# A change to a kernel

A Trainium2 kernel in Tile. Each change is traced through the code before it is run; then its result is given, and at the end why.

## The inputs

From the reference program:

~~~python
D_MODEL = 1024
BATCH = 1
SEQ = 512
DEPTH = 2
ATTN_HEADS_PER_GROUP = 8
ATTN_HEAD_DIM = 128
ATTN_WINDOWS = (128, 512, 2048)
ATTN_DILATIONS = (1, 4, 16)
N_ATTN_GROUPS = 3
ATTN_BLOCK = 128
ROPE_THETA = 500000.0
ROPE_DIM = ATTN_HEAD_DIM // 4
ATTN_QKV_WIDTH = N_ATTN_GROUPS * 3 * ATTN_HEADS_PER_GROUP * ATTN_HEAD_DIM
ATTN_OUT_WIDTH = ATTN_HEADS_PER_GROUP * ATTN_HEAD_DIM
SSM_EXPAND = 2
SSM_D_INNER = SSM_EXPAND * D_MODEL
SSM_HEAD_DIM = 64
SSM_HEADS = SSM_D_INNER // SSM_HEAD_DIM
SSM_STATE = 128
SSM_GROUPS = 8
SSM_CONV = 4
SSM_CHUNK = 128
SSM_CONV_DIM = SSM_D_INNER + 2 * SSM_GROUPS * SSM_STATE
SSM_IN_WIDTH = SSM_D_INNER + SSM_CONV_DIM + SSM_HEADS
D_FF = 2816
FFN_CONV = 3
NORM_EPS = 1e-5
kernel_name = "hybrid_dilated_attn_mamba2_convffn"
_drawn_inputs = setup_inputs
def setup_inputs(seed: int = 0) -> dict:
    key = jax.random.key(seed)
    ks = jax.random.split(key, 20)
    n_attn = (DEPTH + 1) // 2
    n_ssm = DEPTH // 2
    f32 = jnp.float32
    def nrm(k, shape, scale):
        return jax.random.normal(k, shape, dtype=f32) * scale
    u = jax.random.uniform(ks[7], (n_ssm, SSM_HEADS), dtype=f32)
    dt0 = jnp.exp(u * (math.log(0.1) - math.log(0.001)) + math.log(0.001))
    dt0 = jnp.maximum(dt0, 1e-4)
    dt_bias = dt0 + jnp.log(-jnp.expm1(-dt0))
    a_log = jnp.log(jax.random.uniform(ks[8], (n_ssm, SSM_HEADS), dtype=f32, minval=1.0, maxval=16.0))
    return {
        "x": nrm(ks[0], (BATCH, SEQ, D_MODEL), 1.0),
        "mix_norm_w": 1.0 + nrm(ks[1], (DEPTH, D_MODEL), 0.02),
        "attn_w_qkv": nrm(ks[2], (n_attn, D_MODEL, ATTN_QKV_WIDTH), D_MODEL ** -0.5),
        "attn_w_o": nrm(ks[3], (n_attn, ATTN_OUT_WIDTH, D_MODEL), ATTN_OUT_WIDTH ** -0.5),
        "ssm_w_in": nrm(ks[4], (n_ssm, D_MODEL, SSM_IN_WIDTH), D_MODEL ** -0.5),
        "ssm_conv_w": nrm(ks[5], (n_ssm, SSM_CONV, SSM_CONV_DIM), SSM_CONV ** -0.5),
        "ssm_conv_b": nrm(ks[6], (n_ssm, SSM_CONV_DIM), 0.01),
        "ssm_dt_bias": dt_bias,
        "ssm_a_log": a_log,
        "ssm_d": 1.0 + nrm(ks[9], (n_ssm, SSM_HEADS), 0.1),
        "ssm_norm_w": 1.0 + nrm(ks[10], (n_ssm, SSM_D_INNER), 0.02),
        "ssm_w_out": nrm(ks[11], (n_ssm, SSM_D_INNER, D_MODEL), SSM_D_INNER ** -0.5),
        "ffn_norm_w": 1.0 + nrm(ks[12], (DEPTH, D_MODEL), 0.02),
        "ffn_w_up": nrm(ks[13], (DEPTH, D_MODEL, 2 * D_FF), D_MODEL ** -0.5),
        "ffn_conv_w": nrm(ks[14], (DEPTH, FFN_CONV, 2 * D_FF), FFN_CONV ** -0.5),
        "ffn_conv_b": nrm(ks[15], (DEPTH, 2 * D_FF), 0.01),
        "ffn_w_down": nrm(ks[16], (DEPTH, D_FF, D_MODEL), D_FF ** -0.5),
        "final_norm_w": 1.0 + nrm(ks[17], (D_MODEL,), 0.02),
    }
def setup_inputs(seed=0):
    import zlib
    import numpy as np
    out = dict(_drawn_inputs(seed))
    spreads = {}
    factors = {'ssm_conv_b': 5.482, 'ssm_norm_w': 4.131, 'ffn_conv_b': 5.106, 'final_norm_w': 2.876}
    for name, (base, spread) in spreads.items():
        noise = np.random.default_rng([zlib.crc32(name.encode()), seed]).standard_normal(out[name].shape)
        drawn = base * np.exp(spread * noise) if base else spread * noise
        out[name] = __import__('jax').numpy.asarray(drawn.astype(out[name].dtype))
    for name, factor in factors.items():
        out[name] = (out[name] * factor).astype(out[name].dtype)
    return out
~~~

## The kernel

This version passes the check below.

~~~python
import math
from contextlib import ExitStack
import numpy as np
import concourse.bass as bass
import concourse.tile as tile
from concourse import mybir
from concourse._compat import with_exitstack
F32 = mybir.dt.float32
F32R = mybir.dt.float32r
AF = mybir.ActivationFunctionType
ALU = mybir.AluOpType
P = 128
S = 512
D = 1024
KD = D // P
DFF = 2816
NFF = DFF // P
NH = 8
NG = 3
DIL = 4
HD = 128
ROPE = 32
THETA = 500000.0
NSH = 32
NSG = 8
NCH = S // P
EPS = 1e-5
NEG = -1e30
FF_PARTS = ((0, 8), (8, 8), (16, 6))
SSD_PARTS = ((0, 2), (2, 2), (4, 2), (6, 1), (7, 1))
WSO_AT = (0, 4, 8, 12, 14)
C_MIX = 0
C_FFN = C_MIX + 2 * KD
C_FIN = C_FFN + 2 * KD
C_GN = C_FIN + KD
C_SCW = C_GN + 16
C_SCB = C_SCW + 32 * 4
C_FCW = C_SCB + 32
C_FCB = C_FCW + 2 * 44 * 3
C_DSK = C_FCB + 2 * 44
C_DTB = C_DSK + 16
C_ALG = C_DTB + NSH
C_END = C_ALG + NSH
SWAP = [(i + 16) % 32 for i in range(32)]
@with_exitstack
def trunk(ctx: ExitStack, tc: tile.TileContext, A, out):
    nc = tc.nc
    V, SC, G, T = nc.vector, nc.scalar, nc.gpsimd, nc.tensor
    dma = nc.sync.dma_start
    cp = ctx.enter_context(tc.tile_pool(name="cp", bufs=1))
    wr = ctx.enter_context(tc.tile_pool(name="wr", bufs=4))
    wh = ctx.enter_context(tc.tile_pool(name="wh", bufs=4))
    k2 = ctx.enter_context(tc.tile_pool(name="k2", bufs=46))
    sm = ctx.enter_context(tc.tile_pool(name="sm", bufs=4))
    ps = ctx.enter_context(tc.tile_pool(name="ps", bufs=3, space=bass.MemoryType.PSUM))
    att = tc.tile_pool(name="att", bufs=2)
    s3 = att.__enter__()
    def mm_bank(name):
        return ps.tile([P, 512], F32, tag="mm", name=name, bufs=3)
    def aux_bank(name):
        return ps.tile([P, 512], F32, tag="aux", name=name, bufs=3)
    def two_banks(name):
        return ps.tile([P, 1024], F32, tag="S", name=name, bufs=1)
    def t2(name, dtype=F32):
        return k2.tile([P, 512], dtype, tag="t", name=name)
    par = cp.tile([P, C_END], F32, tag="par", name="par")
    ident = cp.tile([P, P], F32, tag="ident", name="ident")
    tri = cp.tile([P, P], F32, tag="tri", name="tri")
    sel_f = cp.tile([64, NSH], F32, tag="self", name="sel_f")
    sel = cp.tile([64, NSH], F32R, tag="sel", name="sel")
    ones = cp.tile([P, P], F32, tag="ones", name="ones")
    mhalf = cp.tile([P, 4], F32, tag="mhalf", name="mhalf")
    xh = [cp.tile([P, S], F32R, tag=f"xh{k}", name=f"xh{k}") for k in range(KD)]
    xl = [cp.tile([P, S], F32R, tag=f"xl{k}", name=f"xl{k}") for k in range(KD)]
    rbc = cp.tile([P, S], F32, tag="rbc", name="rbc")
    rcol = cp.tile([P, 4], F32, tag="rcol", name="rcol")
    dma(par, A["par"])
    V.memset(ones, 1.0)
    V.memset(mhalf, -0.5)
    def col(c):
        return par[:, c : c + 1]
    def load_unit(src, name, n=1024):
        raw = wr.tile([P, 1024], F32, tag="raw", name=f"raw_{name}")
        dma(raw[:, :n], src)
        hi = wh.tile([P, 1024], F32R, tag="hi", name=f"hi_{name}")
        lo = wh.tile([P, 1024], F32R, tag="lo", name=f"lo_{name}")
        SC.copy(hi[:, :n], raw[:, :n])
        V.tensor_tensor(lo[:, :n], raw[:, :n], hi.bitcast(F32)[:, :n], op=ALU.subtract)
        return hi, lo
    def mm3(dst, hi, lo, at, rh, rl, first, last):
        w_h = hi[:, at * P : (at + 1) * P]
        w_l = lo[:, at * P : (at + 1) * P]
        T.matmul(dst, w_h, rh, start=first, stop=False)
        T.matmul(dst, w_h, rl, start=False, stop=False)
        T.matmul(dst, w_l, rh, start=False, stop=last)
    def project(unit, name):
        hi, lo = unit
        t = mm_bank(name)
        for k in range(KD):
            mm3(t, hi, lo, k, xh[k], xl[k], k == 0, k == KD - 1)
        return t
    def prep(k, src, c_w, ssum):
        SC.activation(xh[k], src, AF.Copy, scale=col(c_w + k))
        V.scalar_tensor_tensor(
            xl[k], src, col(c_w + k), xh[k].bitcast(F32), op0=ALU.mult, op1=ALU.subtract
        )
        square(k, src, ssum)
    def square(k, src, ssum):
        if k == 0:
            SC.activation(ssum, src, AF.Square)
        else:
            sq = t2("sq")
            SC.activation(sq, src, AF.Square)
            G.tensor_tensor(ssum, ssum, sq, op=ALU.add)
    def inv_rms(ssum, n, r):
        p = aux_bank("ss")
        for j in range(4):
            T.matmul(p[:, j : j + 1], ssum[:, j * P : (j + 1) * P], ones[:, 0:1], start=True, stop=True)
        ms = sm.tile([P, 4], F32, tag="ms", name="ms")
        V.tensor_scalar(ms, p[:, 0:4], 1.0 / n, EPS, op0=ALU.mult, op1=ALU.add)
        G.tensor_tensor(r, ms, mhalf, op=ALU.pow)
    def along_free(r, name):
        p = aux_bank(name)
        for j in range(4):
            T.matmul(
                p[:, j * P : (j + 1) * P], r[:, j : j + 1].to_broadcast([P, P]), ident,
                start=True, stop=True,
            )
        return p
    def token_scale(ssum):
        inv_rms(ssum, D, rcol)
        p = along_free(rcol, "rb")
        SC.copy(rbc, p)
    ssum = t2("ssum")
    for k in range(KD):
        xp = t2(f"xp{k}")
        dma(xp, A["xp"][k])
        prep(k, xp, C_MIX, ssum)
    dma(ident, A["ident"])
    cr = t2("cr")
    sr = t2("sr")
    dma(cr, A["ropec"])
    dma(sr[0:ROPE, :], A["ropes"])
    masks = []
    for r in range(DIL):
        mk = s3.tile([P, 768], F32, tag="mask", name=f"mask{r}", bufs=4)
        dma(mk, A["mask"][r])
        masks.append(mk)
    token_scale(ssum)
    V.tensor_tensor(cr, cr, rbc, op=ALU.mult)
    V.tensor_tensor(sr[0:ROPE, :], sr[0:ROPE, :], rbc[0:ROPE, :], op=ALU.mult)
    dma(tri, A["tri"])
    dma(sel_f, A["sel"])
    V.tensor_copy(sel, sel_f)
    scale = HD ** -0.5
    oh, ol = [], []
    for h in range(NH):
        q, kk, vt = [], [], []
        for g in range(NG):
            for c, dst in ((0, q), (1, kk)):
                n = f"qk{h}{g}{c}"
                p = project(load_unit(A["wqkv"][(h * NG + g) * 3 + c], n), n)
                t = t2(n)
                V.tensor_tensor(t, p, cr, op=ALU.mult)
                rot = t2("rot" + n)
                V.stream_shuffle(rot[0:ROPE, :], p[0:ROPE, :], SWAP)
                G.tensor_tensor(rot[0:ROPE, :], rot[0:ROPE, :], sr[0:ROPE, :], op=ALU.mult)
                G.tensor_tensor(t[0:ROPE, :], t[0:ROPE, :], rot[0:ROPE, :], op=ALU.add)
                dst.append(t)
            n = f"v{h}{g}"
            p = project(load_unit(A["wqkv"][(h * NG + g) * 3 + 2], n), n)
            t = t2("vT" + n)
            V.tensor_tensor(t, p, rbc, op=ALU.mult)
            pv = aux_bank("pv")
            for j in range(4):
                T.transpose(pv[:, j * P : (j + 1) * P], t[:, j * P : (j + 1) * P], ident)
            vv = t2(n)
            SC.copy(vv, pv)
            vt.append(vv)
        po = aux_bank(f"po{h}")
        for r in range(DIL):
            rs = slice(r * P, (r + 1) * P)
            sc = two_banks("sc")
            T.matmul(sc[:, 0:512], q[0][:, rs], kk[0], start=True, stop=True)
            T.matmul(sc[:, 512:640], q[1][:, rs], kk[1][:, rs], start=True, stop=True)
            T.matmul(sc[:, 640:768], q[2][:, rs], kk[2][:, rs], start=True, stop=True)
            pr = s3.tile([P, 768], F32, tag="pr", name="pr", bufs=2)
            st = sm.tile([P, 4], F32, tag="st", name="st")
            V.tensor_tensor_reduce(
                out=pr, in0=sc[:, 0:768], in1=masks[r], scale=1.0, scalar=NEG * 2,
                op0=ALU.add, op1=ALU.max, accum_out=st[:, 0:1],
            )
            V.tensor_scalar(st[:, 1:2], st[:, 0:1], -scale, None, op0=ALU.mult)
            SC.activation(pr, pr, AF.Exp, bias=st[:, 1:2], scale=scale, accum_out=st[:, 2:3])
            V.reciprocal(st[:, 3:4], st[:, 2:3])
            V.tensor_scalar(pr, pr, st[:, 3:4], None, op0=ALU.mult)
            pt = s3.tile([P, 768], F32, tag="pt", name="pt", bufs=2)
            for a, n in ((0, 4), (4, 2)):
                pp = aux_bank("pp")
                for b in range(n):
                    T.transpose(pp[:, b * P : (b + 1) * P], pr[:, (a + b) * P : (a + b + 1) * P], ident)
                SC.copy(pt[:, a * P : (a + n) * P], pp[:, : n * P])
            for b in range(6):
                v = vt[0][:, b * P : (b + 1) * P] if b < 4 else vt[b - 3][:, rs]
                T.matmul(po[:, rs], v, pt[:, b * P : (b + 1) * P], start=b == 0, stop=b == 5)
        o_h, o_l = t2(f"oh{h}", F32R), t2(f"ol{h}", F32R)
        SC.copy(o_h, po)
        V.tensor_tensor(o_l, po, o_h.bitcast(F32), op=ALU.subtract)
        oh.append(o_h)
        ol.append(o_l)
    att.__exit__(None, None, None)
    lp = ctx.enter_context(tc.tile_pool(name="lp", bufs=1, reuse_waits="tile"))
    xr = [lp.tile([P, S], F32, tag=f"xr{k}", name=f"xr{k}") for k in range(KD)]
    for k in range(KD):
        dma(xr[k], A["xt"][k])
    def natural(ap):
        return ap.rearrange("p (l r) -> p r l", r=DIL)
    ssum = t2("ssum1")
    for m in range(KD):
        hi, lo = load_unit(A["wo"][m], f"wo{m}")
        p = mm_bank(f"wo{m}")
        for h in range(NH):
            mm3(p, hi, lo, h, oh[h], ol[h], h == 0, h == NH - 1)
        V.tensor_tensor(
            natural(xr[m]), natural(xr[m]), p.rearrange("p (r l) -> p r l", r=DIL), op=ALU.add
        )
        prep(m, xr[m], C_FFN, ssum)
    token_scale(ssum)
    def conv(dst, src, c_w, c_b, taps):
        SC.activation(dst, src, AF.Identity, bias=col(c_b), scale=col(c_w + taps - 1))
        for j in range(1, taps):
            V.scalar_tensor_tensor(
                dst[:, j:], src[:, : S - j], col(c_w + taps - 1 - j), dst[:, j:],
                op0=ALU.mult, op1=ALU.add,
            )
    def ffn(layer, done):
        for part, (c0, cn) in enumerate(FF_PARTS):
            gh, gl = [], []
            for c in range(c0, c0 + cn):
                ab = []
                for gu in range(2):
                    i = 2 * c + gu
                    n = f"u{layer}_{i}"
                    p = project(load_unit(A["wup"][layer * 44 + i], n), n)
                    us = t2("us" + n)
                    V.tensor_tensor(us, p, rbc, op=ALU.mult)
                    a = t2("a" + n)
                    conv(a, us, C_FCW + (layer * 44 + i) * 3, C_FCB + layer * 44 + i, 3)
                    ab.append(a)
                SC.activation(ab[0], ab[0], AF.Silu)
                G.tensor_tensor(ab[1], ab[0], ab[1], op=ALU.mult)
                g_h, g_l = t2(f"gh{c}", F32R), t2(f"gl{c}", F32R)
                SC.copy(g_h, ab[1])
                G.tensor_tensor(g_l, ab[1], g_h.bitcast(F32), op=ALU.subtract)
                gh.append(g_h)
                gl.append(g_l)
            for m in range(KD):
                n = cn * P
                i = (layer * len(FF_PARTS) + part) * KD + m
                hi, lo = load_unit(A["wdn"][i][:, :n], f"wd{i}", n)
                p = mm_bank(f"wd{i}")
                for c in range(cn):
                    mm3(p, hi, lo, c, gh[c], gl[c], c == 0, c == cn - 1)
                V.tensor_tensor(xr[m], xr[m], p, op=ALU.add)
                if part == len(FF_PARTS) - 1:
                    done(m)
    ssum_a = t2("ssum2")
    ffn(0, lambda m: prep(m, xr[m], C_MIX + KD, ssum_a))
    token_scale(ssum_a)
    def b3(ap, n):
        return ap.unsqueeze(3).to_broadcast([ap.shape[0], ap.shape[1], ap.shape[2], n])
    p = project(load_unit(A["wdt"], "wdt"), "wdt")
    draw = t2("draw")
    V.tensor_tensor(draw[0:NSH, :], p[0:NSH, :], rbc[0:NSH, :], op=ALU.mult)
    pd = aux_bank("pd")
    for j in range(NCH):
        T.transpose(pd[:, j * NSH : (j + 1) * NSH], draw[0:NSH, j * P : (j + 1) * P], ident[0:NSH, 0:NSH])
    c3 = lambda ap: ap.rearrange("p (c h) -> p c h", c=NCH)
    def cst(name):
        return lp.tile([P, P], F32, tag=name, name=name)
    z, e, s1, sq1, po1, dtt, adt = (cst(n) for n in ("z", "e", "s1", "sq1", "po1", "dtt", "adt"))
    acs, dec, cdec, alg = (cst(n) for n in ("acs", "dec", "cdec", "alg"))
    V.tensor_tensor(
        c3(z), c3(pd[:, 0:P]), par[:, C_DTB : C_DTB + NSH].unsqueeze(1).to_broadcast([P, NCH, NSH]),
        op=ALU.add,
    )
    V.scalar_tensor_tensor(e, z, -1.0, z, op0=ALU.mult, op1=ALU.max)
    SC.activation(e, e, AF.Exp, scale=-1.0)
    V.tensor_scalar(s1, e, 2.0, None, op0=ALU.add)
    V.reciprocal(s1, s1)
    V.tensor_tensor(s1, s1, e, op=ALU.mult)
    V.tensor_tensor(sq1, s1, s1, op=ALU.mult)
    V.tensor_scalar(po1, sq1, 1.0 / 17, None, op0=ALU.mult)
    for i in range(7, 0, -1):
        V.scalar_tensor_tensor(po1, po1, 1.0 / (2 * i + 1), sq1, op0=ALU.add, op1=ALU.mult)
    V.scalar_tensor_tensor(po1, po1, 1.0, s1, op0=ALU.add, op1=ALU.mult)
    V.tensor_scalar(z, z, 0.0, None, op0=ALU.max)
    V.scalar_tensor_tensor(dtt, po1, 2.0, z, op0=ALU.mult, op1=ALU.add)
    SC.activation(alg[:, 0:NSH], par[:, C_ALG : C_ALG + NSH], AF.Exp)
    V.scalar_tensor_tensor(
        c3(adt), c3(dtt), -1.0, alg[:, 0:NSH].unsqueeze(1).to_broadcast([P, NCH, NSH]),
        op0=ALU.mult, op1=ALU.mult,
    )
    pa = aux_bank("pa")
    T.matmul(pa[:, 0:P], tri, adt, start=True, stop=True)
    T.matmul(pa[:, P : 2 * P], ones, adt, start=True, stop=True)
    V.tensor_copy(acs, pa[:, 0:P])
    V.tensor_tensor(dec, pa[:, P : 2 * P], acs, op=ALU.subtract)
    SC.activation(dec, dec, AF.Exp)
    SC.activation(cdec, pa[:, P : 2 * P], AF.Exp)
    pr_ = aux_bank("prow")
    ad2 = lp.tile([P, NCH, 64], F32, tag="ad2", name="ad2")
    V.tensor_copy(ad2[:, :, 0:NSH], c3(adt))
    V.tensor_copy(ad2[:, :, NSH:64], c3(adt))
    for c in range(NCH):
        T.matmul(pr_[0:64, c * P : (c + 1) * P], ad2[:, c, :], tri, start=True, stop=True)
    ar = lp.tile([64, S], F32R, tag="ar", name="ar")
    arh = t2("arh", F32R)
    V.tensor_copy(arh[0:64, :], pr_[0:64, :])
    V.tensor_copy(ar[0:32, :], arh.bitcast(F32)[0:32, :])
    V.tensor_tensor(ar[32:64, :], pr_[32:64, :], arh.bitcast(F32)[32:64, :], op=ALU.subtract)
    dt3, dec3, cd3 = c3(dtt), c3(dec), c3(cdec)
    def ssm_tile(i, c_conv, name):
        p = project(load_unit(A["win"][i], name), name)
        us = t2("us" + name)
        V.tensor_tensor(us, p, rbc, op=ALU.mult)
        if c_conv is None:
            SC.activation(us, us, AF.Silu)
            return us
        a = t2("a" + name)
        conv(a, us, C_SCW + c_conv * 4, C_SCB + c_conv, 4)
        SC.activation(a, a, AF.Silu)
        return a
    def project_group(g, d):
        i = 6 * g
        return [
            lambda: d.update(x0=ssm_tile(i, 2 * g, f"xs{g}0")),
            lambda: d.update(b=ssm_tile(i + 2, 16 + g, f"b{g}")),
            lambda: d.update(c=ssm_tile(i + 3, 24 + g, f"c{g}")),
            lambda: d.update(x1=ssm_tile(i + 1, 2 * g + 1, f"xs{g}1")),
            lambda: d.update(z0=ssm_tile(i + 4, None, f"z{g}0")),
            lambda: d.update(z1=ssm_tile(i + 5, None, f"z{g}1")),
        ]
    two = lambda ap: ap.rearrange("p (h e) -> p h e", h=2)
    v4 = lambda ap, n=NCH: ap.rearrange("p (c h e) -> p c h e", c=n, h=2)
    def scan_group(g, d, ys):
        bt, ct, xs, zs = d["b"], d["c"], (d["x0"], d["x1"]), (d["z0"], d["z1"])
        heads = [slice(4 * g + 2 * x, 4 * g + 2 * x + 2) for x in range(2)]
        xdt, xdd, prev, ee, lm = [], [], [], [], []
        def by_token(x):
            px = aux_bank("px")
            for c in range(NCH):
                T.transpose(px[:, c * P : (c + 1) * P], xs[x][:, c * P : (c + 1) * P], ident)
            t, u = t2("xdt"), t2("xdd")
            V.tensor_tensor(v4(t), v4(px), b3(dt3[:, :, heads[x]], 64), op=ALU.mult)
            V.tensor_tensor(
                v4(u[:, 0:384], 3), v4(t[:, 0:384], 3), b3(dec3[:, 0:3, heads[x]], 64), op=ALU.mult
            )
            xdt.append(t)
            xdd.append(u)
        def states(x):
            pst = aux_bank("pst")
            for c in range(3):
                cs = slice(c * P, (c + 1) * P)
                T.matmul(pst[:, cs], btok[:, cs], xdd[x][:, cs], start=True, stop=True)
            t = t2("prev")
            SC.copy(t[:, 0:P], pst[:, 0:P])
            for c in range(1, 3):
                now, was = slice(c * P, (c + 1) * P), slice((c - 1) * P, c * P)
                V.tensor_tensor(
                    two(t[:, now]), two(t[:, was]),
                    cd3[:, c, heads[x]].unsqueeze(2).to_broadcast([P, 2, 64]), op=ALU.mult,
                )
                V.tensor_tensor(t[:, now], t[:, now], pst[:, now], op=ALU.add)
            prev.append(t)
        def decays(x):
            e_ = t2("ee")
            for hp in range(2):
                h = heads[x].start + hp
                pab = aux_bank("pab")
                T.matmul(pab, sel[:, h : h + 1].to_broadcast([64, P]), ar, start=True, stop=True)
                t = t2("lm")
                for c in range(NCH):
                    cs = slice(c * P, (c + 1) * P)
                    V.tensor_scalar(
                        t[:, cs], pab[:, cs], acs[:, c * NSH + h : c * NSH + h + 1], 0.0,
                        op0=ALU.subtract, op1=ALU.min,
                    )
                half = slice(hp * 64, (hp + 1) * 64)
                SC.activation(e_[half, P:512], pab[half, P:512], AF.Exp)
                SC.activation(t, t, AF.Exp)
                G.tensor_tensor(t, t, cb, op=ALU.mult)
                lm.append(t)
            ee.append(e_)
        def outputs(x):
            py = two_banks("py")
            for c in range(1, NCH):
                T.matmul(
                    py[:, 512 + c * P : 512 + (c + 1) * P], prev[x][:, (c - 1) * P : c * P],
                    ct[:, c * P : (c + 1) * P], start=True, stop=True,
                )
            for hp in range(2):
                for c in range(NCH):
                    cs = slice(c * P, (c + 1) * P)
                    T.matmul(
                        py[hp * 64 : (hp + 1) * 64, cs],
                        xdt[x][:, c * P + hp * 64 : c * P + (hp + 1) * 64], lm[2 * x + hp][:, cs],
                        start=True, stop=True,
                    )
            yt = t2("yt")
            V.tensor_tensor(ee[x][:, P:512], ee[x][:, P:512], py[:, 512 + P : 1024], op=ALU.mult)
            V.scalar_tensor_tensor(
                yt, xs[x], col(C_DSK + 2 * g + x), py[:, 0:512], op0=ALU.mult, op1=ALU.add
            )
            G.tensor_tensor(yt[:, P:512], yt[:, P:512], ee[x][:, P:512], op=ALU.add)
            G.tensor_tensor(yt, yt, zs[x], op=ALU.mult)
            sq = t2("gsq")
            SC.activation(sq, yt, AF.Square)
            return yt, sq
        by_token(0)
        pb = aux_bank("pb")
        for c in range(3):
            T.transpose(pb[:, c * P : (c + 1) * P], bt[:, c * P : (c + 1) * P], ident)
        btok = t2("btok")
        SC.copy(btok[:, 0:384], pb[:, 0:384])
        pc = aux_bank("pc")
        for c in range(NCH):
            cs = slice(c * P, (c + 1) * P)
            T.matmul(pc[:, cs], bt[:, cs], ct[:, cs], start=True, stop=True)
        cb = t2("cb")
        V.tensor_tensor(
            cb.rearrange("p (c i) -> p c i", c=NCH), pc.rearrange("p (c i) -> p c i", c=NCH),
            tri.unsqueeze(1).to_broadcast([P, NCH, P]), op=ALU.mult,
        )
        yield
        decays(0)
        states(0)
        by_token(1)
        yield
        y0, sq0 = outputs(0)
        decays(1)
        states(1)
        yield
        y1, sq1 = outputs(1)
        G.tensor_tensor(sq0, sq0, sq1, op=ALU.add)
        yield
        rg = sm.tile([P, 4], F32, tag="rg", name="rg")
        inv_rms(sq0, 2 * P, rg)
        yield
        prg = along_free(rg, "prg")
        for x, y in enumerate((y0, y1)):
            V.scalar_tensor_tensor(y, y, col(C_GN + 2 * g + x), prg, op0=ALU.mult, op1=ALU.mult)
            y_h, y_l = t2(f"yh{g}{x}", F32R), t2(f"yl{g}{x}", F32R)
            SC.copy(y_h, y)
            V.tensor_tensor(y_l, y, y_h.bitcast(F32), op=ALU.subtract)
            ys.append((y_h, y_l))
    ssum_b = t2("ssum3")
    def write_part(part, ys):
        g0, gn = SSD_PARTS[part]
        kn = 2 * gn
        mu = 8 // kn
        steps = []
        for i in range(KD // mu):
            unit = {}
            def load(unit=unit, i=i):
                n = f"wso{part}{i}"
                unit["w"] = load_unit(A["wso"][WSO_AT[part] + i], n)
            for m2 in range(mu):
                def step(unit=unit, i=i, m2=m2, load=load):
                    if m2 == 0:
                        load()
                    hi, lo = unit["w"]
                    m = mu * i + m2
                    p = mm_bank(f"wso{part}{m}")
                    for c in range(kn):
                        y_h, y_l = ys[2 * g0 + c]
                        mm3(p, hi, lo, m2 * kn + c, y_h, y_l, c == 0, c == kn - 1)
                    V.tensor_tensor(xr[m], xr[m], p, op=ALU.add)
                    if part == len(SSD_PARTS) - 1:
                        prep(m, xr[m], C_FFN + KD, ssum_b)
                steps.append(step)
        return steps
    ys = []
    tiles = [{} for _ in range(NSG)]
    for f in project_group(0, tiles[0]):
        f()
    waiting = []
    for g in range(NSG):
        ahead = project_group(g + 1, tiles[g + 1]) if g + 1 < NSG else []
        fill = []
        n = max(len(ahead), 1)
        share = -(-len(waiting) // n)
        for i in range(n):
            fill.append((ahead[i : i + 1], waiting[i * share : (i + 1) * share]))
        waiting = []
        core = scan_group(g, tiles[g], ys)
        live = True
        for a, w in fill:
            if live:
                live = next(core, StopIteration) is not StopIteration
            for f in a + w:
                f()
        for _ in core:
            pass
        for part, (g0, gn) in enumerate(SSD_PARTS):
            if g == g0 + gn - 1:
                waiting += write_part(part, ys)
    for f in waiting:
        f()
    token_scale(ssum_b)
    ssum_c = t2("ssum4")
    ffn(1, lambda m: square(m, xr[m], ssum_c))
    token_scale(ssum_c)
    for k in range(KD):
        ot = t2("ot")
        V.scalar_tensor_tensor(ot, xr[k], col(C_FIN + k), rbc, op0=ALU.mult, op1=ALU.mult)
        dma(out[k], ot)
def _constants():
    f = np.float32
    t = (np.arange(S).reshape(P, DIL).T).reshape(-1)
    half = ROPE // 2
    inv = (f(THETA) ** (-np.arange(0, ROPE, 2, dtype=f) / f(ROPE))).astype(f)
    ang = (t.astype(f)[:, None] * inv[None, :]).astype(f)
    c, s = np.cos(ang).T.astype(f), np.sin(ang).T.astype(f)
    ropec = np.ones((P, S), f)
    ropec[:half], ropec[half:ROPE] = c, c
    ropes = np.concatenate([-s, s], 0).astype(f)
    mask = np.full((DIL, P, 768), NEG, f)
    l = np.arange(P)
    for r in range(DIL):
        d = (l * DIL + r)[:, None] - t[None, :]
        mask[r, :, 0:512][(d >= 0) & (d <= 128)] = 0
    d = l[:, None] - l[None, :]
    mask[:, :, 512:640][:, (d >= 0)] = 0
    mask[:, :, 640:768][:, (d >= 0) & (d % 4 == 0)] = 0
    tri = (l[:, None] <= l[None, :]).astype(f)
    sel = np.tile(np.eye(NSH, dtype=f), (2, 1))
    return {
        "ropec": ropec, "ropes": ropes, "mask": mask, "ident": np.eye(P, dtype=f),
        "tri": tri, "sel": sel,
    }
def _cols(a):
    return np.asarray(a).reshape(-1, P).T
def _layout(i):
    a = {k: np.asarray(v) for k, v in i.items()}
    f = np.float32
    xt = a["x"].reshape(S, D).T
    xp = xt.reshape(D, P, DIL).transpose(0, 2, 1).reshape(KD, P, S)
    w = {"xt": xt.reshape(KD, P, S), "xp": xp}
    w["wqkv"] = (
        a["attn_w_qkv"][0].reshape(KD, P, NG, 3, NH, HD).transpose(4, 2, 3, 1, 0, 5).reshape(72, P, D)
    )
    w["wo"] = a["attn_w_o"][0].reshape(NH, P, KD, P).transpose(2, 1, 0, 3).reshape(KD, P, D)
    w["wup"] = (
        a["ffn_w_up"].reshape(2, KD, P, 2, NFF, P).transpose(0, 4, 3, 2, 1, 5).reshape(88, P, D)
    )
    dn = a["ffn_w_down"].reshape(2, NFF, P, KD, P)
    wdn = np.zeros((2, len(FF_PARTS), KD, P, 8, P), f)
    for part, (c0, cn) in enumerate(FF_PARTS):
        wdn[:, part, :, :, :cn] = dn[:, c0 : c0 + cn].transpose(0, 3, 2, 1, 4)
    w["wdn"] = wdn.reshape(-1, P, 1024)
    win = a["ssm_w_in"][0]
    tiles = win[:, : 48 * P].reshape(KD, P, 48, P).transpose(2, 1, 0, 3).reshape(48, P, D)
    order = []
    for g in range(NSG):
        order += [16 + 2 * g, 17 + 2 * g, 32 + g, 40 + g, 2 * g, 2 * g + 1]
    w["win"] = tiles[order]
    wdt = np.zeros((KD, P, P), f)
    wdt[:, :, :NSH] = win[:, 48 * P :].reshape(KD, P, NSH)
    w["wdt"] = wdt.transpose(1, 0, 2).reshape(P, D)
    wo = a["ssm_w_out"][0].reshape(NSG, 2, P, KD, P)
    units = []
    for g0, gn in SSD_PARTS:
        kn = 2 * gn
        t = wo[g0 : g0 + gn].reshape(kn, P, kn * KD // 8, 8 // kn, P)
        units.append(t.transpose(2, 1, 3, 0, 4).reshape(-1, P, D))
    w["wso"] = np.concatenate(units, 0)
    par = np.zeros((P, C_END), f)
    par[:, C_MIX:C_FFN] = _cols(a["mix_norm_w"])
    par[:, C_FFN:C_FIN] = _cols(a["ffn_norm_w"])
    par[:, C_FIN:C_GN] = _cols(a["final_norm_w"])
    par[:, C_GN:C_SCW] = _cols(a["ssm_norm_w"])
    par[:, C_SCW:C_SCB] = a["ssm_conv_w"][0].reshape(4, 32, P).transpose(2, 1, 0).reshape(P, -1)
    par[:, C_SCB:C_FCW] = _cols(a["ssm_conv_b"])
    fo = lambda t: t.reshape(t.shape[:-1] + (2, NFF, P))
    par[:, C_FCW:C_FCB] = fo(a["ffn_conv_w"]).transpose(4, 0, 3, 2, 1).reshape(P, -1)
    par[:, C_FCB:C_DSK] = fo(a["ffn_conv_b"]).transpose(3, 0, 2, 1).reshape(P, -1)
    par[:, C_DSK:C_DTB] = _cols(np.repeat(a["ssm_d"][0], 64))
    par[:, C_DTB:C_ALG] = a["ssm_dt_bias"]
    par[:, C_ALG:C_END] = a["ssm_a_log"]
    w["par"] = par
    return w
def kernel(**inputs):
    import concourse.bacc as bacc
    from concourse.bass_utils import run_bass_kernel_spmd
    arrays = {**_layout(inputs), **_constants()}
    nc = bacc.Bacc("TRN2", target_bir_lowering=False, num_devices=1)
    feed, aps = {}, {}
    for name, a in arrays.items():
        a = np.ascontiguousarray(a)
        feed[f"in_{name}"] = a
        aps[name] = nc.dram_tensor(f"in_{name}", a.shape, mybir.dt.from_np(a.dtype), kind="ExternalInput").ap()
    out = nc.dram_tensor("out", (KD, P, S), F32, kind="ExternalOutput").ap()
    with tile.TileContext(nc, schedule_with_timeline_sim=True) as tc:
        trunk(tc, aps, out)
    r = run_bass_kernel_spmd(nc, [feed], core_ids=[0])
    return np.ascontiguousarray(np.asarray(r.results[0]["out"]).reshape(D, S).T).reshape(1, S, D)
~~~

## The check

Each version is built for the chip and then run in the instruction-level simulator with its race detector on. The run must end, and the outputs must be finite and agree with the reference within bounds. A version can fail by a data race, a semaphore race, a deadlock, NaN or inf, wrong values, a read of memory that it has not written, or a refusal by the build. The simulator fills memory that was never written with NaN and refuses most reads of bytes that still belong to an earlier tile. Tile gives a tile its slot at its first write; tiles of one tag take their slots in the order in which the code first writes them, while other ready work may be reordered; a deadlock over slots is found when the kernel is built.

## Change 1, to the kernel above

~~~diff
--- before.py
+++ after.py
@@ -74,18 +74,20 @@
     xl = [cp.tile([P, S], F32R, tag=f"xl{k}", name=f"xl{k}") for k in range(KD)]
     rbc = cp.tile([P, S], F32, tag="rbc", name="rbc")
     rcol = cp.tile([P, 4], F32, tag="rcol", name="rcol")
-    dma(par, A["par"])
+    dma(par[:, :C_FFN], A["par"][:, :C_FFN])
     V.memset(ones, 1.0)
     V.memset(mhalf, -0.5)
     def col(c):
         return par[:, c : c + 1]
-    def load_unit(src, name, n=1024):
+    def load_unit(src, name, n=1024, pieces=1):
         raw = wr.tile([P, 1024], F32, tag="raw", name=f"raw_{name}")
-        dma(raw[:, :n], src)
         hi = wh.tile([P, 1024], F32R, tag="hi", name=f"hi_{name}")
         lo = wh.tile([P, 1024], F32R, tag="lo", name=f"lo_{name}")
-        SC.copy(hi[:, :n], raw[:, :n])
-        V.tensor_tensor(lo[:, :n], raw[:, :n], hi.bitcast(F32)[:, :n], op=ALU.subtract)
+        for i in range(pieces):
+            s = slice(i * n // pieces, (i + 1) * n // pieces)
+            dma(raw[:, s], src[:, s])
+            SC.copy(hi[:, s], raw[:, s])
+            V.tensor_tensor(lo[:, s], raw[:, s], hi.bitcast(F32)[:, s], op=ALU.subtract)
         return hi, lo
     def mm3(dst, hi, lo, at, rh, rl, first, last):
         w_h = hi[:, at * P : (at + 1) * P]
@@ -93,12 +95,32 @@
         T.matmul(dst, w_h, rh, start=first, stop=False)
         T.matmul(dst, w_h, rl, start=False, stop=False)
         T.matmul(dst, w_l, rh, start=False, stop=last)
-    def project(unit, name):
-        hi, lo = unit
+    early = {}
+    def project(src, name):
+        if name in early:
+            return early.pop(name)
+        hi, lo = load_unit(src, name)
         t = mm_bank(name)
         for k in range(KD):
             mm3(t, hi, lo, k, xh[k], xl[k], k == 0, k == KD - 1)
         return t
+    def norm_and_project(ssum, srcs):
+        units = [(load_unit(src, name), mm_bank(name), name) for src, name in srcs]
+        def part(i, ks):
+            (hi, lo), t, _ = units[i]
+            for k in ks:
+                mm3(t, hi, lo, k, xh[k], xl[k], k == 0, k == KD - 1)
+        part(0, range(KD - 1))
+        part(1, range(KD - 1))
+        part(0, [KD - 1])
+        part(1, [KD - 1])
+        inv_rms(ssum, D, rcol)
+        part(2, range(4))
+        p = along_free(rcol, "rb")
+        SC.copy(rbc, p)
+        part(2, range(4, KD))
+        for _, t, name in units:
+            early[name] = t
     def prep(k, src, c_w, ssum):
         SC.activation(xh[k], src, AF.Copy, scale=col(c_w + k))
         V.scalar_tensor_tensor(
@@ -112,10 +134,13 @@
             sq = t2("sq")
             SC.activation(sq, src, AF.Square)
             G.tensor_tensor(ssum, ssum, sq, op=ALU.add)
-    def inv_rms(ssum, n, r):
+    def inv_rms(ssum, n, r, more=None):
         p = aux_bank("ss")
         for j in range(4):
-            T.matmul(p[:, j : j + 1], ssum[:, j * P : (j + 1) * P], ones[:, 0:1], start=True, stop=True)
+            js = slice(j * P, (j + 1) * P)
+            T.matmul(p[:, j : j + 1], ssum[:, js], ones[:, 0:1], start=True, stop=more is None)
+            if more is not None:
+                T.matmul(p[:, j : j + 1], more[:, js], ones[:, 0:1], start=False, stop=True)
         ms = sm.tile([P, 4], F32, tag="ms", name="ms")
         V.tensor_scalar(ms, p[:, 0:4], 1.0 / n, EPS, op0=ALU.mult, op1=ALU.add)
         G.tensor_tensor(r, ms, mhalf, op=ALU.pow)
@@ -127,16 +152,69 @@
                 start=True, stop=True,
             )
         return p
-    def token_scale(ssum):
-        inv_rms(ssum, D, rcol)
-        p = along_free(rcol, "rb")
-        SC.copy(rbc, p)
+    def down(n, load, ms, operand, kn, done):
+        held = None
+        def finish():
+            m, p, hi, lo, at = held
+            mm3(p, hi, lo, at + kn - 1, *operand(kn - 1), kn == 1, True)
+            done(m, p)
+        for m in ms:
+            hi, lo, at = load(m)
+            p = mm_bank(f"{n}{m}")
+            for c in range(kn - 1):
+                mm3(p, hi, lo, at + c, *operand(c), c == 0, False)
+            if held:
+                finish()
+            held = (m, p, hi, lo, at)
+        finish()
+    vt = {}
+    def v_steps(g, half, pieces=1):
+        state = {}
+        n = f"v{g}{half}"
+        def load(u):
+            if u not in state:
+                state[u] = load_unit(A["wv"][(g * 2 + half) * 4 + u], f"{n}{u}", pieces=pieces)
+            return state[u]
+        def step(u):
+            if u == 0:
+                state["p"] = [mm_bank(f"{n}{j}") for j in range(3)] + [aux_bank(f"{n}3")]
+            hi, lo = load(u)
+            for j in range(4):
+                js = slice(j * P, (j + 1) * P)
+                for b in range(2):
+                    k = 2 * u + b
+                    bs = slice(b * 512, (b + 1) * 512)
+                    p = state["p"][j]
+                    T.matmul(p, xh[k][:, js], hi[:, bs], start=k == 0, stop=False)
+                    T.matmul(p, xl[k][:, js], hi[:, bs], start=False, stop=False)
+                    T.matmul(p, xh[k][:, js], lo[:, bs], start=False, stop=k == KD - 1)
+            if u == 3:
+                tiles = []
+                for j in range(4):
+                    v = t2(f"{n}_{j}")
+                    SC.activation(v, state["p"][j], AF.Copy, scale=rcol[:, j : j + 1])
+                    tiles.append(v)
+                vt[g, half] = tiles
+        return load, [lambda u=u: step(u) for u in range(4)]
     ssum = t2("ssum")
-    for k in range(KD):
-        xp = t2(f"xp{k}")
-        dma(xp, A["xp"][k])
-        prep(k, xp, C_MIX, ssum)
-    dma(ident, A["ident"])
+    load, first = v_steps(0, 0, 2)
+    with tc.manual_schedule(engines={mybir.EngineType.SP}):
+        for k in range(KD):
+            xp = t2(f"xp{k}")
+            dma(xp, A["xp"][k])
+            prep(k, xp, C_MIX, ssum)
+            if k % 2 == 0:
+                load(k // 2)
+            elif k < 7:
+                first[k // 2]()
+        dma(ident, A["ident"])
+        dma(par[:, C_FFN:], A["par"][:, C_FFN:])
+    inv_rms(ssum, D, rcol)
+    first[3]()
+    for f in v_steps(1, 0)[1]:
+        f()
+    rb = along_free(rcol, "rb")
+    SC.copy(rbc, rb)
     cr = t2("cr")
     sr = t2("sr")
     dma(cr, A["ropec"])
@@ -146,39 +224,35 @@
         mk = s3.tile([P, 768], F32, tag="mask", name=f"mask{r}", bufs=4)
         dma(mk, A["mask"][r])
         masks.append(mk)
-    token_scale(ssum)
     V.tensor_tensor(cr, cr, rbc, op=ALU.mult)
     V.tensor_tensor(sr[0:ROPE, :], sr[0:ROPE, :], rbc[0:ROPE, :], op=ALU.mult)
     dma(tri, A["tri"])
     dma(sel_f, A["sel"])
     V.tensor_copy(sel, sel_f)
+    for f in v_steps(2, 0)[1]:
+        f()
+    qk = {}
+    def qk_step(h, g, c):
+        n = f"qk{h}{g}{c}"
+        p = project(A["wqk"][(h * NG + g) * 2 + c], n)
+        t = t2(n)
+        V.tensor_tensor(t, p, cr, op=ALU.mult)
+        rot = t2("rot" + n)
+        V.stream_shuffle(rot[0:ROPE, :], p[0:ROPE, :], SWAP)
+        G.tensor_tensor(rot[0:ROPE, :], rot[0:ROPE, :], sr[0:ROPE, :], op=ALU.mult)
+        G.tensor_tensor(t[0:ROPE, :], t[0:ROPE, :], rot[0:ROPE, :], op=ALU.add)
+        qk[h, g, c] = t
+    def qk_steps(h):
+        return [lambda g=g, c=c: qk_step(h, g, c) for g in range(NG) for c in range(2)]
     scale = HD ** -0.5
     oh, ol = [], []
-    for h in range(NH):
-        q, kk, vt = [], [], []
-        for g in range(NG):
-            for c, dst in ((0, q), (1, kk)):
-                n = f"qk{h}{g}{c}"
-                p = project(load_unit(A["wqkv"][(h * NG + g) * 3 + c], n), n)
-                t = t2(n)
-                V.tensor_tensor(t, p, cr, op=ALU.mult)
-                rot = t2("rot" + n)
-                V.stream_shuffle(rot[0:ROPE, :], p[0:ROPE, :], SWAP)
-                G.tensor_tensor(rot[0:ROPE, :], rot[0:ROPE, :], sr[0:ROPE, :], op=ALU.mult)
-                G.tensor_tensor(t[0:ROPE, :], t[0:ROPE, :], rot[0:ROPE, :], op=ALU.add)
-                dst.append(t)
-            n = f"v{h}{g}"
-            p = project(load_unit(A["wqkv"][(h * NG + g) * 3 + 2], n), n)
-            t = t2("vT" + n)
-            V.tensor_tensor(t, p, rbc, op=ALU.mult)
-            pv = aux_bank("pv")
-            for j in range(4):
-                T.transpose(pv[:, j * P : (j + 1) * P], t[:, j * P : (j + 1) * P], ident)
-            vv = t2(n)
-            SC.copy(vv, pv)
-            vt.append(vv)
+    def attend(h):
+        q, kk = ([qk[h, g, c] for g in range(NG)] for c in range(2))
+        half = h // 4
+        es = slice(h % 4 * P, (h % 4 + 1) * P)
+        prs, pts = {}, {}
         po = aux_bank(f"po{h}")
-        for r in range(DIL):
+        def scores(r):
             rs = slice(r * P, (r + 1) * P)
             sc = two_banks("sc")
             T.matmul(sc[:, 0:512], q[0][:, rs], kk[0], start=True, stop=True)
@@ -194,20 +268,59 @@
             SC.activation(pr, pr, AF.Exp, bias=st[:, 1:2], scale=scale, accum_out=st[:, 2:3])
             V.reciprocal(st[:, 3:4], st[:, 2:3])
             V.tensor_scalar(pr, pr, st[:, 3:4], None, op0=ALU.mult)
+            prs[r] = pr
+        def by_key(r):
             pt = s3.tile([P, 768], F32, tag="pt", name="pt", bufs=2)
             for a, n in ((0, 4), (4, 2)):
                 pp = aux_bank("pp")
                 for b in range(n):
-                    T.transpose(pp[:, b * P : (b + 1) * P], pr[:, (a + b) * P : (a + b + 1) * P], ident)
+                    T.transpose(pp[:, b * P : (b + 1) * P], prs[r][:, (a + b) * P : (a + b + 1) * P], ident)
                 SC.copy(pt[:, a * P : (a + n) * P], pp[:, : n * P])
+            pts[r] = pt
+        def values(r):
+            rs = slice(r * P, (r + 1) * P)
             for b in range(6):
-                v = vt[0][:, b * P : (b + 1) * P] if b < 4 else vt[b - 3][:, rs]
-                T.matmul(po[:, rs], v, pt[:, b * P : (b + 1) * P], start=b == 0, stop=b == 5)
+                v = vt[0, half][b] if b < 4 else vt[b - 3, half][r]
+                T.matmul(po[:, rs], v[:, es], pts[r][:, b * P : (b + 1) * P], start=b == 0, stop=b == 5)
+        for r in range(DIL + 2):
+            if r >= 2:
+                values(r - 2)
+            if 1 <= r <= DIL:
+                by_key(r - 1)
+            if r < DIL:
+                scores(r)
+            if r < DIL + 1:
+                yield
         o_h, o_l = t2(f"oh{h}", F32R), t2(f"ol{h}", F32R)
         SC.copy(o_h, po)
         V.tensor_tensor(o_l, po, o_h.bitcast(F32), op=ALU.subtract)
         oh.append(o_h)
         ol.append(o_l)
+    def weave(core, stages, fill):
+        done = 0
+        for i in range(stages):
+            next(core, None)
+            until = -(-len(fill) * (i + 1) // stages)
+            for f in fill[done:until]:
+                f()
+            done = until
+    wo_held = {}
+    def wo_first(m):
+        hi, lo = load_unit(A["wo"][m], f"wo{m}")
+        p = mm_bank(f"wo{m}")
+        for h in range(NH - 1):
+            mm3(p, hi, lo, h, oh[h], ol[h], h == 0, False)
+        wo_held[m] = (hi, lo, p)
+    for f in qk_steps(0):
+        f()
+    for h in range(NH):
+        if h < NH - 1:
+            fill = qk_steps(h + 1)
+            if 1 <= h <= 3:
+                fill += v_steps(h - 1, 1)[1]
+        else:
+            fill = [lambda m=m: wo_first(m) for m in range(3)]
+        weave(attend(h), DIL + 2, fill)
     att.__exit__(None, None, None)
     lp = ctx.enter_context(tc.tile_pool(name="lp", bufs=1, reuse_waits="tile"))
     xr = [lp.tile([P, S], F32, tag=f"xr{k}", name=f"xr{k}") for k in range(KD)]
@@ -217,15 +330,14 @@
         return ap.rearrange("p (l r) -> p r l", r=DIL)
     ssum = t2("ssum1")
     for m in range(KD):
-        hi, lo = load_unit(A["wo"][m], f"wo{m}")
-        p = mm_bank(f"wo{m}")
-        for h in range(NH):
-            mm3(p, hi, lo, h, oh[h], ol[h], h == 0, h == NH - 1)
+        if m not in wo_held:
+            wo_first(m)
+        hi, lo, p = wo_held[m]
+        mm3(p, hi, lo, NH - 1, oh[-1], ol[-1], False, True)
         V.tensor_tensor(
             natural(xr[m]), natural(xr[m]), p.rearrange("p (r l) -> p r l", r=DIL), op=ALU.add
         )
         prep(m, xr[m], C_FFN, ssum)
-    token_scale(ssum)
     def conv(dst, src, c_w, c_b, taps):
         SC.activation(dst, src, AF.Identity, bias=col(c_b), scale=col(c_w + taps - 1))
         for j in range(1, taps):
@@ -241,7 +353,7 @@
                 for gu in range(2):
                     i = 2 * c + gu
                     n = f"u{layer}_{i}"
-                    p = project(load_unit(A["wup"][layer * 44 + i], n), n)
+                    p = project(A["wup"][layer * 44 + i], n)
                     us = t2("us" + n)
                     V.tensor_tensor(us, p, rbc, op=ALU.mult)
                     a = t2("a" + n)
@@ -254,22 +366,24 @@
                 G.tensor_tensor(g_l, ab[1], g_h.bitcast(F32), op=ALU.subtract)
                 gh.append(g_h)
                 gl.append(g_l)
-            for m in range(KD):
-                n = cn * P
+            n = cn * P
+            def load(m):
                 i = (layer * len(FF_PARTS) + part) * KD + m
-                hi, lo = load_unit(A["wdn"][i][:, :n], f"wd{i}", n)
-                p = mm_bank(f"wd{i}")
-                for c in range(cn):
-                    mm3(p, hi, lo, c, gh[c], gl[c], c == 0, c == cn - 1)
+                return (*load_unit(A["wdn"][i][:, :n], f"wd{i}", n), 0)
+            def add(m, p):
                 V.tensor_tensor(xr[m], xr[m], p, op=ALU.add)
                 if part == len(FF_PARTS) - 1:
                     done(m)
+            down(f"wd{layer}{part}", load, range(KD), lambda c: (gh[c], gl[c]), cn, add)
+    def up_first(layer):
+        return [(A["wup"][layer * 44 + i], f"u{layer}_{i}") for i in range(3)]
+    norm_and_project(ssum, up_first(0))
     ssum_a = t2("ssum2")
     ffn(0, lambda m: prep(m, xr[m], C_MIX + KD, ssum_a))
-    token_scale(ssum_a)
+    norm_and_project(ssum_a, [(A["wdt"], "wdt"), (A["win"][0], "xs00"), (A["win"][2], "b0")])
     def b3(ap, n):
         return ap.unsqueeze(3).to_broadcast([ap.shape[0], ap.shape[1], ap.shape[2], n])
-    p = project(load_unit(A["wdt"], "wdt"), "wdt")
+    p = project(A["wdt"], "wdt")
     draw = t2("draw")
     V.tensor_tensor(draw[0:NSH, :], p[0:NSH, :], rbc[0:NSH, :], op=ALU.mult)
     pd = aux_bank("pd")
@@ -321,7 +435,7 @@
     V.tensor_tensor(ar[32:64, :], pr_[32:64, :], arh.bitcast(F32)[32:64, :], op=ALU.subtract)
     dt3, dec3, cd3 = c3(dtt), c3(dec), c3(cdec)
     def ssm_tile(i, c_conv, name):
-        p = project(load_unit(A["win"][i], name), name)
+        p = project(A["win"][i], name)
         us = t2("us" + name)
         V.tensor_tensor(us, p, rbc, op=ALU.mult)
         if c_conv is None:
@@ -344,7 +458,7 @@
     two = lambda ap: ap.rearrange("p (h e) -> p h e", h=2)
     v4 = lambda ap, n=NCH: ap.rearrange("p (c h e) -> p c h e", c=n, h=2)
     def scan_group(g, d, ys):
-        bt, ct, xs, zs = d["b"], d["c"], (d["x0"], d["x1"]), (d["z0"], d["z1"])
+        bt, ct, xs = d["b"], d["c"], (d["x0"], d["x1"])
         heads = [slice(4 * g + 2 * x, 4 * g + 2 * x + 2) for x in range(2)]
         xdt, xdd, prev, ee, lm = [], [], [], [], []
         def by_token(x):
@@ -413,7 +527,7 @@
                 yt, xs[x], col(C_DSK + 2 * g + x), py[:, 0:512], op0=ALU.mult, op1=ALU.add
             )
             G.tensor_tensor(yt[:, P:512], yt[:, P:512], ee[x][:, P:512], op=ALU.add)
-            G.tensor_tensor(yt, yt, zs[x], op=ALU.mult)
+            V.tensor_tensor(yt, yt, d[f"z{x}"], op=ALU.mult)
             sq = t2("gsq")
             SC.activation(sq, yt, AF.Square)
             return yt, sq
@@ -442,7 +556,7 @@
         states(1)
         yield
         y1, sq1 = outputs(1)
-        G.tensor_tensor(sq0, sq0, sq1, op=ALU.add)
+        V.tensor_tensor(sq0, sq0, sq1, op=ALU.add)
         yield
         rg = sm.tile([P, 4], F32, tag="rg", name="rg")
         inv_rms(sq0, 2 * P, rg)
@@ -459,61 +573,58 @@
         g0, gn = SSD_PARTS[part]
         kn = 2 * gn
         mu = 8 // kn
-        steps = []
-        for i in range(KD // mu):
-            unit = {}
-            def load(unit=unit, i=i):
-                n = f"wso{part}{i}"
-                unit["w"] = load_unit(A["wso"][WSO_AT[part] + i], n)
-            for m2 in range(mu):
-                def step(unit=unit, i=i, m2=m2, load=load):
-                    if m2 == 0:
-                        load()
-                    hi, lo = unit["w"]
-                    m = mu * i + m2
-                    p = mm_bank(f"wso{part}{m}")
-                    for c in range(kn):
-                        y_h, y_l = ys[2 * g0 + c]
-                        mm3(p, hi, lo, m2 * kn + c, y_h, y_l, c == 0, c == kn - 1)
-                    V.tensor_tensor(xr[m], xr[m], p, op=ALU.add)
-                    if part == len(SSD_PARTS) - 1:
-                        prep(m, xr[m], C_FFN + KD, ssum_b)
-                steps.append(step)
-        return steps
+        units = {}
+        def step(m):
+            i, at = divmod(m, mu)
+            if i not in units:
+                units[i] = load_unit(A["wso"][WSO_AT[part] + i], f"wso{part}{i}")
+            hi, lo = units[i]
+            p = mm_bank(f"wso{part}{m}")
+            for c in range(kn):
+                mm3(p, hi, lo, at * kn + c, *ys[2 * g0 + c], c == 0, c == kn - 1)
+            V.tensor_tensor(xr[m], xr[m], p, op=ALU.add)
+            if part == len(SSD_PARTS) - 1:
+                prep(m, xr[m], C_FFN + KD, ssum_b)
+        return [lambda m=m: step(m) for m in range(KD)]
     ys = []
     tiles = [{} for _ in range(NSG)]
-    for f in project_group(0, tiles[0]):
+    groups = [project_group(g, tiles[g]) for g in range(NSG)]
+    for f in groups[0]:
         f()
-    waiting = []
+    write = [write_part(i, ys) for i in range(len(SSD_PARTS))]
     for g in range(NSG):
-        ahead = project_group(g + 1, tiles[g + 1]) if g + 1 < NSG else []
-        fill = []
-        n = max(len(ahead), 1)
-        share = -(-len(waiting) // n)
-        for i in range(n):
-            fill.append((ahead[i : i + 1], waiting[i * share : (i + 1) * share]))
-        waiting = []
-        core = scan_group(g, tiles[g], ys)
-        live = True
-        for a, w in fill:
-            if live:
-                live = next(core, StopIteration) is not StopIteration
-            for f in a + w:
-                f()
-        for _ in core:
-            pass
-        for part, (g0, gn) in enumerate(SSD_PARTS):
-            if g == g0 + gn - 1:
-                waiting += write_part(part, ys)
-    for f in waiting:
+        fill = list(groups[g + 1]) if g < NSG - 1 else []
+        if g in (2, 4):
+            fill += write[g // 2 - 1]
+        if g == NSG - 2:
+            fill = fill[:4]
+        if g == NSG - 1:
+            fill = groups[g][4:] + write[2] + write[3]
+        weave(scan_group(g, tiles[g], ys), 6, fill)
+    for f in write[4]:
         f()
-    token_scale(ssum_b)
+    norm_and_project(ssum_b, up_first(1))
     ssum_c = t2("ssum4")
-    ffn(1, lambda m: square(m, xr[m], ssum_c))
-    token_scale(ssum_c)
+    last = {}
+    def finish(m):
+        if m < KD - 1:
+            square(m, xr[m], ssum_c)
+        else:
+            last["sq"] = t2("sq")
+            SC.activation(last["sq"], xr[m], AF.Square)
+        w = t2(f"xw{m}")
+        SC.activation(w, xr[m], AF.Copy, scale=col(C_FIN + m))
+        last[m] = w
+    ffn(1, finish)
+    inv_rms(ssum_c, D, rcol, last["sq"])
+    p = along_free(rcol, "rb")
+    SC.copy(rbc, p)
     for k in range(KD):
         ot = t2("ot")
-        V.scalar_tensor_tensor(ot, xr[k], col(C_FIN + k), rbc, op0=ALU.mult, op1=ALU.mult)
+        if k % 3 == 1:
+            G.tensor_tensor(ot, last[k], rbc, op=ALU.mult)
+        else:
+            V.tensor_tensor(ot, last[k], p, op=ALU.mult)
         dma(out[k], ot)
 def _constants():
     f = np.float32
@@ -547,8 +658,10 @@
     xt = a["x"].reshape(S, D).T
     xp = xt.reshape(D, P, DIL).transpose(0, 2, 1).reshape(KD, P, S)
     w = {"xt": xt.reshape(KD, P, S), "xp": xp}
-    w["wqkv"] = (
-        a["attn_w_qkv"][0].reshape(KD, P, NG, 3, NH, HD).transpose(4, 2, 3, 1, 0, 5).reshape(72, P, D)
+    qkv = a["attn_w_qkv"][0].reshape(KD, P, NG, 3, NH, HD)
+    w["wqk"] = qkv[:, :, :, :2].transpose(4, 2, 3, 1, 0, 5).reshape(48, P, D)
+    w["wv"] = (
+        qkv[:, :, :, 2].reshape(4, 2, P, NG, 2, 512).transpose(3, 4, 0, 2, 1, 5).reshape(24, P, D)
     )
     w["wo"] = a["attn_w_o"][0].reshape(NH, P, KD, P).transpose(2, 1, 0, 3).reshape(KD, P, D)
     w["wup"] = (
~~~

### Trace

1. The hunks in the diff's order.
 - `par` is loaded in two column ranges, and `load_unit` gains `pieces`.
 - `project` takes a source and an `early` dict. `norm_and_project` is new and uses three `mm` banks.
 - `inv_rms` gains `more`.
 - `down` is new, with one unit held back.
 - `v_steps` is new: three `mm` banks plus one `aux`, four `t` tiles per call.
 - The first phase runs under `manual_schedule` for SP.
 - Attention becomes a generator with `weave`, and `wo_first` holds three banks.
 - `ffn` uses `down`.
 - The scan's z multiply and `sq0` add move from G to V. `write_part` and the group loop are rewritten.
 - The ending stores `xw` tiles. The layout splits `wqkv` into `wqk` and `wv`.

2. `par`. `dma(par[:, :C_FFN]...)` covers columns 0..15. The first phase reads `col(C_MIX + k)`, at most column 7. Columns 16 and up arrive by the DMA after `ident`. The first later read is `C_FFN + m` in the `wo` loop, which is traced after that write, so it depends on it. Written before read.

3. `load_unit` with two pieces: slices 0:512 and 512:1024, so all 1024 columns of raw, hi and lo are written. With `n=768` and one piece the slice is 0:768, and the part-2 `down` reads c up to 5, ending at 768. Closed.

4. Layout of `wv`. The slice has shape (8,128,3,8,128), reshaped to (4,2,P,3,2,512), then transposed to (g, half, u, P, b, 512). The index `(g*2+half)*4+u` matches, and columns `b*512` hold chunk k=2u+b. `wqk` is (h,g,c,P,k,HD) with index `(h*NG+g)*2+c`. Both match.

5. `v_steps` arithmetic. `T.matmul(p, xh[k][:, js], hi[:, bs], ...)` gives tokens on partitions and 512 head columns, 2 KiB, one bank. Start falls only at k=0 and stop at k=7 on the last product. All operands are F32R. The scale `rcol[:, j:j+1]` is per token, as `inv_rms` lays it out. `values` takes `v[:, es]` with es=(h%4)*128 from tile b of group 0, or tile r of groups 1 and 2. That is the same key block as the removed `vt` slices.

6. First phase order. k=0: load u0. k=1: `first[0]` reads xh[0], xh[1], both prepared. k=2: load u1. k=5: `first[2]`. k=6: load u3. k=7: nothing, then `first[3]` after `inv_rms`. Could four units choke the pools? raw, hi and lo have four slots each, so all four fit. SP in program order meets the eight `xp` tiles with k2 nearly empty. `ss` takes a second aux slot while v holds one. `rcol` is written before `first[3]` scales by it. No cycle.

7. Does weaving exhaust PSUM? For h=1..3 the fill has 10 items, with boundaries 2,4,5,7,9,10. The six qk steps end in stage 4, and v step 0 follows there. From then no other item asks for `mm` until step 3 evacuates. Aux holds `po`, `v..3` and one `pp`, which is three slots. Each `pp` is freed by its `SC.copy` before the next needs it. The last v step follows the final `values(3)`. Closed.

8. k2 has 46 slots. The worst place is h=3: cr and sr 2, oh/ol of three heads 6, half 0 twelve, half 1 for g=0,1 eight, current qk 6, next qk 6, total 40, plus a `rot`. By the last v step the current qk tiles are finished after `scores(3)` (34). Two o tiles make 36, and four v tiles make 40 even with half 0 still counted. At h=6 it is 2+12+12+12=38. It fits.

9. Is half 1 ready at h=4? `v_steps(h-1,1)` at h=1,2,3 covers g=0,1,2. `xh` and `rcol` are not rewritten until the `wo` loop and the norm after it. Closed.

10. `attend`: six `next` calls cover r=0..5, with five yields, and o tiles are appended on the sixth. pr and pt each have two slots; at r=2 the order is values(0), by_key(1), scores(2), so at most two are live. At h=7 `wo_first` finds seven oh entries and holds three mm banks and three of four hi/lo units. The later loop frees each before `wo_first(3)`. Closed.

11. `norm_and_project`: units 0 and 1 go k=0..6, then 7; unit 2 goes 0..3 and 4..7. Every k appears once. Bits stay per bank, and the three groups sit in three banks. The Trainium skill's PSUM page says `first_mm` clears only its own bank and written quadrants, so these open groups do not disturb one another. The names `u0_0..2`, `u1_0..2`, `wdt`, `xs00`, `b0` equal the names passed to `project`. While `xs00` and `b0` wait, the dt code uses only aux.

12. `down`: m=0 writes c=0..cn-2; m=1 does the same; then `finish` completes m=0, and the last `finish` completes m=7. Two banks and two units are live. `load` reads `n` after `n = cn * P`, inside the same part. Closed.

13. Scan loop. Write 0 at g=2 needs groups 0,1; write 1 at g=4 needs 2,3; writes 2 and 3 at g=7 need 4..6; write 4 runs after. At g=6 the fill is x0,b,c,x1, so `d["x1"]` exists when scan 7 starts. z0,z1 are in the first stage's three items of 18, before `outputs(0)` in stage three. Five yields make six stages. ys peaks at 12 at g=7 with no next group, so k2 has room. V on two SBUF tiles starting at partition 0 is legal.

14. Ending: with `more`, each column j gets start then an accumulating matmul. A start on column 1 clears bits of a finished column 0, whose data remain. `last["sq"]` is written at m=7, and square k=0 seeds ssum. G reads `rbc` in SBUF; V reads `p`, one PSUM input. Every `ot` is fully written.

15. Nothing found fails. The riskiest access is the v group holding three `mm` banks and an aux through the weave; it is closed by v steps coming after all six qk steps, with one aux left for `pp`. The remaining doubt is `manual_schedule`, whose definition is left out. The forecast is a pass.

Verdict before the run: it passes the check (chance of passing: 88 in 100).

### Result

The version passed the check.

## Why change 1 passed

A near version read memory that it had not written, or went out of bounds:

~~~text
RuntimeError: Attempt to read data for sbuf tensor xh1_84 (id: 14) accessed memory that's uninitialized
~~~

From that version to this one:

~~~diff
--- before.py
+++ after.py
@@ -171,9 +171,13 @@
     def v_steps(g, half, pieces=1):
         state = {}
+        n = f"v{g}{half}"
+        def load(u):
+            if u not in state:
+                state[u] = load_unit(A["wv"][(g * 2 + half) * 4 + u], f"{n}{u}", pieces=pieces)
+            return state[u]
         def step(u):
-            n = f"v{g}{half}"
             if u == 0:
                 state["p"] = [mm_bank(f"{n}{j}") for j in range(3)] + [aux_bank(f"{n}3")]
-            hi, lo = load_unit(A["wv"][(g * 2 + half) * 4 + u], f"{n}{u}", pieces=pieces if u == 0 else 1)
+            hi, lo = load(u)
             for j in range(4):
                 js = slice(j * P, (j + 1) * P)
@@ -192,7 +196,7 @@
                     tiles.append(v)
                 vt[g, half] = tiles
-        return [lambda u=u: step(u) for u in range(4)]
+        return load, [lambda u=u: step(u) for u in range(4)]
     ssum = t2("ssum")
-    first = v_steps(0, 0, 2)
+    load, first = v_steps(0, 0, 2)
     with tc.manual_schedule(engines={mybir.EngineType.SP}):
         for k in range(KD):
@@ -200,5 +204,7 @@
             dma(xp, A["xp"][k])
             prep(k, xp, C_MIX, ssum)
-            if k % 2 == 0 and k < 6:
+            if k % 2 == 0:
+                load(k // 2)
+            elif k < 7:
                 first[k // 2]()
         dma(ident, A["ident"])
@@ -206,5 +212,5 @@
     inv_rms(ssum, D, rcol)
     first[3]()
-    for f in v_steps(1, 0):
+    for f in v_steps(1, 0)[1]:
         f()
     rb = along_free(rcol, "rb")
@@ -224,5 +230,5 @@
     dma(sel_f, A["sel"])
     V.tensor_copy(sel, sel_f)
-    for f in v_steps(2, 0):
+    for f in v_steps(2, 0)[1]:
         f()
     qk = {}
@@ -312,5 +318,5 @@
             fill = qk_steps(h + 1)
             if 1 <= h <= 3:
-                fill += v_steps(h - 1, 1)
+                fill += v_steps(h - 1, 1)[1]
         else:
             fill = [lambda m=m: wo_first(m) for m in range(3)]
~~~

The place that could most easily break is the order of V-projection steps against `prep` in the first phase. `step(u)` consumes two chunks, since `k = 2 * u + b` runs over `b in range(2)`: step 0 reads `xh[0]`, `xh[1]` and their `xl` partners.

This version calls `first[k // 2]()` only in the branch `elif k < 7`, so on k = 1, 3, 5. Each call follows `prep(k, ...)` for the higher chunk of its pair: 1, 3 and 5. `first[3]()` runs after the loop, when `xh[6]` and `xh[7]` exist. On even trips only `load(k // 2)` runs, and it touches weights alone.

The near version called the step under `if k % 2 == 0 and k < 6:`. At k = 0, step 0 then read `xh[1]`, which `prep(1, ...)` wrote one trip later. Its message names `xh1_84` as uninitialized, which is that read. The calls at k = 2 and k = 4 would have read `xh[3]` and `xh[5]` too early in the same way (not run).

The rule comes from the code, the check and the message: Tile orders conflicting accesses by the order in which they are written, so a read written before the first write has no producer, and the simulator fills unwritten memory with NaN and refuses a matmul's read of it.

On a chip. No chip run of this version is shown, and a pass in the simulator leaves that open.

The trace in hindsight. The forecast was right. Step 6 decided it: "k=1: `first[0]` reads xh[0], xh[1], both prepared", together with "k=5: `first[2]`" and `first[3]` after the loop. It left out k = 3 and k = 4, where `first[1]` reads the prepared `xh[2]`, `xh[3]` and `load(2)` runs.

One premise is false: step 13 has ys peak "at g=7 with no next group", but at g = 2 and g = 4 the sixth stage appends four ys tiles before the last two write steps, so twelve are live there beside the six tiles of the next group. The other steps hold. Recounted: the weave boundaries 2, 4, 5, 7, 9, 10; the k2 totals 40 and 38; the 18 fill items at g = 7.

Step 13 rested on a guess, "so k2 has room", with no sum of the scan's tiles. Step 15 rested on the left-out definition of `manual_schedule`. The pass settles both for this build and simulator.

To carry over. When a change interleaves a consumer with the loop that prepares its operands, list for each trip the chunks the consumer reads, and check that the last of them is written earlier in program order.
